# A change to a kernel

A Trainium2 kernel in raw Bass for eight cores. Each change is traced through the code before it is run; then its result is given, and at the end why.

## The inputs

From the reference program:

~~~python
D_MODEL = 1024
BATCH = 4
SEQ = 4096
DEPTH = 1
ATTN_HEADS = 4
ATTN_HEAD_DIM = 64
ATTN_WIDTH = ATTN_HEADS * 2 * ATTN_HEAD_DIM
CONV_WIDTH = D_MODEL // 2
CONV_K = 3
Q_BLOCK = 128
NORM_EPS = 1e-6
LAMBDA_PARAM_STD = 0.1
IN_SPLITS = (
    ATTN_WIDTH,
    ATTN_WIDTH,
    ATTN_WIDTH,
    ATTN_WIDTH,
    CONV_WIDTH,
    CONV_WIDTH,
    CONV_WIDTH,
    CONV_WIDTH,
    D_MODEL,
    D_MODEL,
)
IN_COLS = sum(IN_SPLITS)
kernel_name = "hybrid_diffattn_shortconv_gated_merge"
def setup_inputs(seed: int = 0) -> dict:
    key = jax.random.key(seed)
    ks = jax.random.split(key, 16)
    f32 = jnp.float32
    nrm = lambda k, shape, s: jax.random.normal(k, shape, f32) * s
    return {
        "x": nrm(ks[0], (BATCH, SEQ, D_MODEL), 1.0),
        "w_in": nrm(ks[1], (DEPTH, D_MODEL, IN_COLS), D_MODEL ** -0.5),
        "lambda_q1": nrm(ks[2], (DEPTH, ATTN_HEAD_DIM), LAMBDA_PARAM_STD),
        "lambda_k1": nrm(ks[3], (DEPTH, ATTN_HEAD_DIM), LAMBDA_PARAM_STD),
        "lambda_q2": nrm(ks[4], (DEPTH, ATTN_HEAD_DIM), LAMBDA_PARAM_STD),
        "lambda_k2": nrm(ks[5], (DEPTH, ATTN_HEAD_DIM), LAMBDA_PARAM_STD),
        "subln_gain": 1.0 + nrm(ks[6], (DEPTH, 2 * ATTN_HEAD_DIM), 0.02),
        "conv_w": nrm(ks[7], (DEPTH, CONV_K, CONV_WIDTH), CONV_K ** -0.5),
        "w_attn_o": nrm(ks[8], (DEPTH, ATTN_WIDTH, D_MODEL), ATTN_WIDTH ** -0.5),
        "w_conv_o": nrm(ks[9], (DEPTH, CONV_WIDTH, D_MODEL), CONV_WIDTH ** -0.5),
        "b_merge": nrm(ks[10], (DEPTH, 2 * D_MODEL), 0.01),
        "w_out": nrm(ks[11], (DEPTH, D_MODEL, D_MODEL), D_MODEL ** -0.5),
        "g_pre": 1.0 + nrm(ks[12], (DEPTH, D_MODEL), 0.02),
        "g_post": 1.0 + nrm(ks[13], (DEPTH, D_MODEL), 0.02),
    }
~~~

## The kernel

This version passes the check below. Parts that the changes do not touch are left out, as marked.

~~~python
import contextlib
import math
import ml_dtypes
import numpy as np
import concourse.bass as bass
import concourse.mybir as mybir
from concourse.bass_utils import run_bass_kernel_spmd
F32 = mybir.dt.float32
BF16 = mybir.dt.bfloat16
AF = mybir.ActivationFunctionType
ALU = mybir.AluOpType
D = 1024
KC = 8
# ... lines 14 to 17 left out
LAM_INIT = 0.8 - 0.6 * math.exp(-0.3 * 0)
SLOPES = [2.0 ** (-8.0 * (i + 1) / 4) for i in range(4)]
NPT = 3
NZ = 2
NR = 6
NX, NXN = 6, 4
# ... lines 24 to 36 stand in the diff
BLOCKS.append((2, 0))
NBLK = len(BLOCKS)
def group_units(s):
    def full(j):
        return [(j, [(qb, qb) for qb in range(4)], False)]
    def diag(dl, place=None):
        return [(4 * s + dl, [(qb, qb if place is None else place) for qb in range(dl, 4)], True)]
# ... lines 44 to 50 left out
GROUPS = [(s, h) for one, two in ((3, 0), (2, 1)) for h in range(4) for s in (one, two)]
S_ORDER = [3, 0, 2, 1]
UNITS = []
for g_, (s_, h_) in enumerate(GROUPS):
    gu_ = group_units(s_)
    UNITS += [(g_, s_, h_, u_, k_ == 0, k_ == len(gu_) - 1) for k_, u_ in enumerate(gu_)]
NU = len(UNITS)
NG = len(GROUPS)
# ... lines 59 to 64 stand in the diff
    n, kds = PIECES[p]
    _, s, h, segs, _, _ = UNITS[n]
    at = {}
    for j, cols, _ in segs:
        for qb, cb in cols:
            at[cb] = float(SLOPES[h] * 256.0 * (j - (4 * s + qb if h == 0 else 4 * s + 1.5)))
    runs = []
    for cb in sorted(at):
# ... lines 73 to 79 left out
def av_list(n, kds, masked):
    _, s, h, segs, first, _ = UNITS[n]
    order = []
    for j, cols, dg in segs:
        for k, (qb, cb) in enumerate(cols):
            if (dg and k == 0) == masked:
                order += [(kd, m, qb, cb, j) for kd in kds for m in range(2)]
    if first:
        order.sort(key=lambda x: (2 if x[1] == 0 else 0) + (x[2] == 3) * (1 if x[1] else -1))
    elif h:
        order.sort(key=lambda x: (x[0], x[1]))
    return order
def key_query_steps():
# ... lines 93 to 113 stand in the diff
def deal():
    order = {"pe": [], "act": [], "dve": [], "pool": []}
    clock = {"pe": 0.0, "act": 0.0, "dve": 0.0, "pool": 0.0}
    lag = {"pe": 0.22, "act": 0.13, "dve": 0.13, "pool": 0.15}
    end = {}
    def did(eng, item, cost):
        order[eng].append(item)
        clock[eng] += cost
        end[item] = clock[eng] + lag[eng]
# ... lines 123 to 129 left out
    sides = []
    conv = []
    for q in range(16 + CONV_LAG):
        if q < 16:
            conv += ([("halo", q // 4)] if q % 4 == 0 else []) + [("cc", q // 4, q % 4), ("cx", q // 4, q % 4)]
        if q >= CONV_LAG:
            conv += [("cb", (q - CONV_LAG) // 4, (q - CONV_LAG) % 4), ("zc", (q - CONV_LAG) // 4, (q - CONV_LAG) % 4)]
    kq = [("kq", *x) for x in KQ_LATE]
# ... lines 138 to 144 stand in the diff
    att_done = 0
    vec = []
# ... lines 147 to 175 stand in the diff
            return x
        return None
    while True:
        if (nx["qk"] == len(PIECES) and nx["av"] == len(PIECES) and not avm and len(sides) == NSIDE and cur is None
                and not vec and not pool_q and nx["epi"] == NG and nx["tr"] == NG):
            break
        eng = min(clock, key=lambda k: (clock[k], k))
        now = clock[eng]
        cands = []
        if eng == "pe":
            p = nx["qk"]
            if p < len(PIECES):
                n, kds = PIECES[p]
                prior = []
                for kd in kds:
                    q = p - 1
                    while q >= 0 and kd not in PIECES[q][1]:
                        q -= 1
# ... lines 194 to 200 stand in the diff
            p = nx["av"]
            if p < len(PIECES):
                n = PIECES[p][0]
                g, s, h, segs, first, last = UNITS[n]
                t = when(("exp", p))
                if first and p == PIECES_OF[n][0] and g:
                    t = None if avm or t is None else when(("exp", p), ("epi", g - 1))
                if t is not None:
                    cands.append((t, 2, ("av", p)))
            if avm:
# ... lines 211 to 225 stand in the diff
                PIECES[min(nx["exp"], len(PIECES) - 1)][1][0] - PIECES[min(nx["av"], len(PIECES) - 1)][1][0])
            ahead = side_time / total_side - (att_done / total_att if total_att else 0.0)
            pick = None
            if ready:
                def rank(c):
                    kind = c[2][0]
                    if kind == "qk":
# ... lines 233 to 241 left out
                pick = ready[0][2]
                if pick[0] in ("side", "open") and ahead >= AHEAD_MAX and nx["av"] < len(PIECES):
                    pick = None
            if pick is None:
                times = [c[0] for c in cands if c[0] > now]
                clock["pe"] = max(now + 0.02, min(times + [now + 0.3]))
                continue
# ... lines 249 to 255 stand in the diff
                k = len(av_list(n, kds, False))
                att_done += k / 4.0
                did("pe", pick, 0.0567 * k)
                if n in MASKED and pick[1] == PIECES_OF[n][-1]:
                    avm.append(n)
                if UNITS[n][5] and pick[1] == PIECES_OF[n][-1] and n not in MASKED:
# ... lines 262 to 269 left out
            else:
                if pick[0] == "open":
                    x = pick[1]
                    if x[0] == "kq":
                        kq.pop(0)
                    elif x[0] in ("z", "tr"):
                        nx[x[0]] += 1
                    else:
# ... lines 278 to 283 stand in the diff
                item = ("side", len(sides) - 1, k)
                did("pe", item, cost)
# ... lines 286 to 292 stand in the diff
                    vec.append(("out", len(sides) - 1))
            continue
        if eng == "act":
            p = nx["exp"]
            if p < len(PIECES):
                n = PIECES[p][0]
# ... lines 299 to 329 left out
        if eng == "dve":
            for item in vec:
# ... lines 332 to 380 left out
                elif kind == "tap":
# ... lines 382 to 389 left out
                    cost, rank = (0.49 if k == 2 else 0.75), (1.5 if ("cb", q // 4, q % 4) in sides else TAP_RANK)
                elif kind == "cgate":
                    t = when(("zc_in", item[1]))
                    cost, rank = 0.7, 5
                if t is not None:
                    cands.append((t, rank, item, cost))
            first_out = [x for x in vec if x[0] == "out"]
            cands = [c for c in cands if c[2][0] != "out" or c[2] == first_out[0]]
            ready = [c for c in cands if c[0] <= now]
            if not ready:
                times = [c[0] for c in cands]
                clock["dve"] = max(now + 0.02, min(times + [now + 0.3]))
                continue
            ready.sort(key=lambda c: c[1])
            item, cost = ready[0][2:]
            vec.remove(item)
            did("dve", item, cost)
# ... lines 407 to 413 stand in the diff
                    end["z_in", x[1]] = end[item]
                    vec.append(("zgain", x[1]))
                elif x[0] == "cx":
                    q = 4 * x[1] + x[2]
                    end["cx_in", q] = end[item]
                    pool_q.append(("halo_in", q))
                    vec += [("tap", q, 2), ("tap", q, 1), ("tap", q, 0)]
                elif x[0] == "zc":
                    q = 4 * x[1] + x[2]
# ... lines 423 to 431 stand in the diff
            elif kind == "ms":
                pool_q.append(("rs", item[1]))
                vec += [("gate", item[1], qb) for qb in range(4)]
            continue
        for item in pool_q:
            if item[0] == "halo_in":
                need, cost = [("cx_in", item[1])], 0.4
                if item[1] >= 2:
                    need.append(("tap", item[1] - 2, 0))
            elif item[0] == "rs":
                need, cost = [("ms", item[1])], 1.25
            else:
                need, cost = [], 0.6
            t = when(*need)
            if t is not None:
                cands.append((t, item, cost))
        ready = [c for c in cands if c[0] <= now]
        if not ready:
            times = [c[0] for c in cands]
            clock["pool"] = max(now + 0.02, min(times + [now + 0.3]))
            continue
        item, cost = ready[0][1:]
        pool_q.remove(item)
# ... lines 455 to 463 stand in the diff
        self.seen = {}
    def wait_ge(self, sem, value):
        if self.seen.get(id(sem), 0) < value:
            self.seen[id(sem)] = value
            self.engine.wait_ge(sem, value)
def build_program():
# ... lines 470 to 485 left out
    fsc_d = din("fsc", [128, 8])
# ... lines 487 to 493 stand in the diff
    mask_rank = {n: k + 1 for k, n in enumerate(MASKED)}
    av_rank, group_rank = {}, {}
    for item in order["pe"]:
        if item[0] in ("av", "avm"):
            av_rank[item] = len(av_rank) + 1
            n_ = PIECES[item[1]][0] if item[0] == "av" else item[1]
# ... lines 500 to 505 stand in the diff
        w_order += [32 + j, 40 + j, ("y", j)]
    with contextlib.ExitStack() as st:
        K = 1024
        ARENA_BYTES = 212736
        arena = st.enter_context(nc.sbuf_tensor("arena", [128, ARENA_BYTES // 2], BF16))
        psum = st.enter_context(nc.psum_tensor("psum", [128, 8, 512], F32))
        def reg(off, nbytes, dt):
            assert off + nbytes <= ARENA_BYTES, (off, nbytes)
            a = arena[:, off // 2:(off + nbytes) // 2]
            return a.bitcast(F32) if dt == F32 else a
        def bank(b):
            return psum[:, b, :]
# ... lines 518 to 520 left out
        def take(n):
            nonlocal o
            r = o
            o += (n + 63) // 64 * 64
            return r
# ... lines 526 to 567 left out
        wk = [reg(take(2 * K), 2 * K, BF16).rearrange("p (a b) -> p a b", a=KC) for _ in range(4)]
        wq = [reg(take(2 * K), 2 * K, BF16).rearrange("p (a b) -> p a b", a=KC) for _ in range(4)]
# ... lines 570 to 573 left out
        ring = [reg(a, 2 * K, BF16).rearrange("p (a b) -> p a b", a=KC) for a in [take(2 * K) for _ in range(4)] + late_ring]
        wz_off = take(8 * K)
        wz = reg(wz_off, 8 * K, BF16).rearrange("p (a b) -> p a b", a=KC)
        sz_off = take(4 * K)
        sz = [reg(sz_off + i * 2 * K, 2 * K, F32).rearrange("p (b n) -> p b n", b=4) for i in range(2)]
        gconvT = reg(take(16 * K), 16 * K, BF16).rearrange("p (c t) -> p c t", c=4)
        side_off = o
        ccs = reg(take(2 * K), 2 * K, F32)
        prod = [reg(take(2112), 2080, F32).rearrange("p (b n) -> p b n", b=4) for _ in range(2)]
# ... lines 583 to 588 stand in the diff
        tmp = [reg(v_off + 16 * K + i * 2 * K, 2 * K, F32) for i in range(8)]
        assert side_off + NOS * 4 * K <= ARENA_BYTES
# ... lines 591 to 614 left out
        d_x = [sem(f"x_landed{b}") for b in range(NX)]
# ... lines 616 to 623 left out
        d_ring = [sem(f"ring_landed{i}") for i in range(NR)]
# ... lines 625 to 649 left out
        s_prob = sem("probabilities_stored")
# ... lines 651 to 657 left out
        s_full = sem("side_tile_full")
        s_out = sem("side_tile_taken")
        s_tanh = sem("side_tanh")
# ... lines 661 to 692 left out
        def oacc(m, qb):
            bk, k = (4 + m, qb) if qb < 3 else (6, m)
# ... lines 695 to 699 left out
        def sync_program(engine):
            sp = Once(engine)
            def x_load(n):
# ... lines 703 to 706 left out
                engine.dma_start(out=xring[n % NX][0:rows_of(n), :], in_=x_source(n)).then_inc(d_x[n % NX], 16)
# ... lines 708 to 734 left out
            sp.wait_ge(s_out, NSIDE)
# ... lines 736 to 748 left out
        def tensor_program(engine):
# ... lines 750 to 755 left out
            def transposes(n):
                if n >= NBLK:
                    return
                rows, nb, bk = rows_of(n), n % NXN, n % 2
# ... lines 760 to 767 left out
            def values(n):
                kd, i = BLOCKS[n]
                pe.wait_ge(s_ht, n + 1)
                if n >= 2:
                    pe.wait_ge(s_v, n - 1)
                for kc in range(KC):
                    pe.wait_ge(d_wv[kc // 2], 16)
                    h = hTo[:, kc, i * 128:(i + 1) * 128] if kd == 0 else hTp[(i // 4) % 2][:, kc, (i % 4) * 128:(i % 4 + 1) * 128]
# ... lines 776 to 782 stand in the diff
            tile = 0
            for n in range(NBLK):
                if n < EARLY:
                    values(n)
# ... lines 787 to 791 left out
                for what, kd, t, h in KQ_STEPS[n]:
# ... lines 793 to 796 left out
                    pe.wait_ge((d_wk if what == "k" else d_wq)[h], 16)
# ... lines 798 to 804 left out
            pe.wait_ge(s_kq, len(KQ_EARLY))
            def scores(p):
# ... lines 807 to 813 stand in the diff
                    while q >= 0 and kd not in PIECES[q][1]:
                        q -= 1
                    if q >= 0:
                        pe.wait_ge(s_prob, q + 1)
                    for j, cols, _ in segs:
# ... lines 819 to 826 left out
            def products(n, kds, masked):
# ... lines 828 to 832 left out
                for kd, m, qb, cb, j in av_list(n, kds, masked):
                    acc, bk = oacc(m, qb)
                    if opened.get(bk) != g and g:
                        pe.wait_ge(s_epi, 8 * (g - 1) + {5: 5, 6: 7, 4: 8}[bk])
                    mm = engine.matmul(acc, lhsT=PT[n % NPT][:, 2 * kd + m, cb * 128:(cb + 1) * 128], rhs=V[:, kd * 16 + j, h, :],
                                       start=(opened.get(bk) != g), stop=last, skip_group_check=True)
                    opened[bk] = g
# ... lines 840 to 849 stand in the diff
                    pe.wait_ge(d_wz, 16)
                    qb = k // 2
                    for kc in range(4 * (k % 2), 4 * (k % 2) + 4):
                        i0 = (4 * s + qb) * 128
# ... lines 854 to 860 stand in the diff
                                           start=(k == 0 and kc == 0), stop=(kc == KC - 1), skip_group_check=True)
                elif x[0] == "tr":
                    g = x[1]
                    pe.wait_ge(s_gate, 4 * g + 4)
                    for qb in range(4):
# ... lines 866 to 872 stand in the diff
                    mm.then_inc(s_full, 1)
            for item in order["pe"]:
                if item[0] == "qk":
                    scores(item[1])
                elif item[0] == "av":
                    n, kds = PIECES[item[1]]
                    pe.wait_ge(s_prob, item[1] + 1)
                    products(n, kds, False)
                elif item[0] == "avm":
                    products(item[1], (0, 1), True)
                else:
# ... lines 884 to 897 stand in the diff
                    mm.then_inc(s_gatemm, 1)
                pe.wait_ge(d_ring[(w + 2) % NR], ring_landed(w + 2))
                for br, half in ((0, gattnT), (1, gconvT)):
                    if m >= 2:
                        pe.wait_ge(s_mprod, 2 * (m - 2) + br + 1)
                    if m < 4:
                        if br == 0:
# ... lines 905 to 912 stand in the diff
                    mm.then_inc(s_branch, 1)
            pe.wait_ge(d_wo, 16)
            for n in range(NB):
                i = OUT[n]
                b0 = 2 * (n % 4)
                pe.wait_ge(s_y, 4 * (KC - 1) + S_ORDER.index(i // 4) + 1)
# ... lines 919 to 928 left out
        def scalar_program(engine):
            act = Once(engine)
            def statistics(n):
# ... lines 932 to 934 left out
                act.wait_ge(d_x[b], x_landed(n))
# ... lines 936 to 939 left out
                engine.activation(out=sd0[0:rows, n:n + 1], in_=ss0[0:rows, n:n + 1], func=AF.Sqrt, bias=S_EPSD[0:rows, :],
                                  scale=1.0 / D).then_inc(s_root, 1)
# ... lines 942 to 944 left out
            for n in range(NBLK):
# ... lines 946 to 953 left out
                for what, kd, t, h in KQ_STEPS[n]:
                    act.wait_ge(s_kqmm, tile + 1)
                    engine.copy(out=kq_dst(what, kd, t, h), in_=bank(4 + tile % 4)).then_inc(s_kq, 1)
                    tile += 1
            def exponentials(p):
# ... lines 959 to 965 left out
                ins.then_inc(s_prob, 1)
            def side_tanh(i):
                x = SIDES[i]
                slot = tanh_slot(x)
                users = [k for k in tanh_tiles if k < i and tanh_slot(SIDES[k]) == slot]
                if users:
                    y = SIDES[users[-1]]
                    if y[0] == "z":
                        act.wait_ge(s_out, users[-1] + 1)
# ... lines 975 to 981 stand in the diff
                else:
                    side_tanh(item[1])
            for m in range(NM):
                j = m // 4
                for br in range(2):
                    act.wait_ge(s_gatemm, 2 * m + br + 1)
# ... lines 988 to 990 left out
                    engine.activation(out=tmp[u], in_=bank(4 * (m % 2) + br), func=AF.Tanh, scale=0.5,
                                      bias=bm[:, 8 * br + j:8 * br + j + 1]).then_inc(s_mtanh, 1)
            def out_root(n):
                act.wait_ge(s_eps4, 1)
                engine.activation(out=sdf[:, n:n + 1], in_=ssf[:, n:n + 1], func=AF.Sqrt, bias=S_EPSD, scale=1.0 / D).then_inc(s_oroot, 1)
            for n in range(NB - 1):
                b0 = 2 * (n % 4)
# ... lines 998 to 1003 left out
            b0 = 2 * (n % 4)
# ... lines 1005 to 1013 left out
        def vector_program(engine):
            ve = Once(engine)
            engine.memset(att_t[0:1, 0:128], 1.0).then_inc(s_onerow, 1)
            for half in range(2):
                ve.wait_ge(s_grow, half + 1)
                engine.tensor_copy(out=gpre[:, half * 512:(half + 1) * 512], in_=bank(6 + half)).then_inc(s_gpre, 1)
# ... lines 1020 to 1031 left out
            def store_block(n):
# ... lines 1033 to 1037 left out
                elif kd == 1:
                    dst = hTp[(i // 4) % 2][:, :, (i % 4) * 128:(i % 4 + 1) * 128]
                    if i >= 8:
                        ve.wait_ge(s_kqmm, max(k for k, x in enumerate(KQ_EARLY) if x[0] == "k" and x[1:3] == (1, i // 4 - 2)) + 1)
# ... lines 1042 to 1084 left out
            def mask_diagonals(n):
# ... lines 1086 to 1092 left out
                    mv = mask.unsqueeze(2).broadcast_to([128, 4, w, 128])
                ve.wait_ge(s_prob, PIECES_OF[n][-1] + 1)
# ... lines 1095 to 1101 stand in the diff
                elif x[0] == "z":
                    g = x[1]
                    ve.wait_ge(s_tanh, tanh_rank[i])
                    if g >= NZ:
                        ve.wait_ge(s_gate, 4 * (g - NZ) + 4)
                    engine.scalar_tensor_tensor(out=sz[g % NZ].rearrange("p b n -> p (b n)"), in0=tt[tanh_slot(x)], scalar=1.0, in1=bank(bk),
                                                op0=ALU.add, op1=ALU.mult).then_inc(s_out, 1)
                elif x[0] == "halo":
                    if x[1]:
                        ve.wait_ge(s_halo, 4 * x[1])
                    engine.tensor_copy(out=hcc, in_=bank(bk)[:, 0:32]).then_inc(s_hcopy, 1)
                    ve.wait_ge(s_hcopy, x[1] + 1)
                    engine.tensor_tensor(out=hpair, in0=bank(bk)[:, 32:64].rearrange("p (b n) -> p b n", b=NB),
                                         in1=hcc.rearrange("p (b n) -> p b n", b=NB), op=ALU.mult).then_inc(s_out, 1)
                elif x[0] == "tr":
                    s, h = GROUPS[x[1]]
                    engine.tensor_copy(out=gattnT[:, h, s * 512:(s + 1) * 512], in_=bank_bf16(bk)[:, 0:512]).then_inc(s_out, 1)
                else:
# ... lines 1120 to 1122 left out
                    if x[0] == "cc":
                        engine.tensor_copy(out=ccs, in_=bank(bk)).then_inc(s_out, 1)
                    elif x[0] == "cx":
                        ve.wait_ge(s_out, side_at["cc", c, t] + 1)
                        if q >= 2:
                            ve.wait_ge(s_tap, 3 * (q - 2) + 3)
                        engine.tensor_tensor(out=prod[b][:, :, 2:130], in0=bank(bk).rearrange("p (b n) -> p b n", b=4),
                                             in1=ccs.rearrange("p (b n) -> p b n", b=4), op=ALU.mult).then_inc(s_out, 1)
                    elif x[0] == "cb":
                        ve.wait_ge(s_tap, 3 * q + 3)
                        engine.tensor_tensor(out=utf, in0=bank(bk), in1=utf, op=ALU.mult).then_inc(s_out, 1)
                    else:
                        ve.wait_ge(s_tanh, tanh_rank[i])
                        ve.wait_ge(s_out, side_at["cb", c, t] + 1)
                        if q >= 2:
                            ve.wait_ge(s_cgate, q - 1)
                        engine.tensor_tensor(out=zr[b], in0=bank(bk), in1=utf, op=ALU.mult).then_inc(s_out, 1)
            def tap(q, k):
                c, t = q // 4, q % 4
                b = t % 2
                if k == 2:
                    ve.wait_ge(s_out, side_at["cx", c, t] + 1)
                    if q >= 2:
                        ve.wait_ge(s_out, side_at["zc", (q - 2) // 4, (q - 2) % 4] + 1)
# ... lines 1147 to 1153 left out
            def conv_gate(q):
                c, t = q // 4, q % 4
                ve.wait_ge(s_out, side_at["zc", c, t] + 1)
                engine.scalar_tensor_tensor(out=gconvT[:, c, t * 512:(t + 1) * 512], in0=tt[tanh_slot(("zc", c, t))], scalar=1.0, in1=zr[t % 2],
                                            op0=ALU.add, op1=ALU.mult).then_inc(s_cgate, 1)
# ... lines 1159 to 1194 left out
            def head_gate(g, qb):
# ... lines 1196 to 1198 left out
                if g >= 2:
                    ve.wait_ge(s_full, side_at["tr", g - 2] + 1)
                engine.scalar_tensor_tensor(out=gat[ob][:, qb, :], in0=oraw[ob][:, qb, :], scalar=S_RS[ob][:, qb:qb + 1],
                                            in1=sz[g % NZ][:, qb, :], op0=ALU.mult, op1=ALU.mult).then_inc(s_gate, 1)
            def z_gain(g):
                ve.wait_ge(s_out, side_at["z", g] + 1)
                gv = gainb.unsqueeze(1).broadcast_to([128, 4, 128])
                engine.tensor_tensor(out=sz[g % NZ], in0=sz[g % NZ], in1=gv, op=ALU.mult).then_inc(s_zgain, 1)
# ... lines 1207 to 1225 left out
            for m in range(NM):
                for br in range(2):
                    u = (2 * m + br) % 8
                    ve.wait_ge(s_mtanh, 2 * m + br + 1)
                    ve.wait_ge(s_branch, 2 * m + br + 1)
# ... lines 1231 to 1233 left out
            for n in range(NB - 1):
                b, b0 = n % NOS, 2 * (n % 4)
# ... lines 1236 to 1248 left out
            b, b0 = n % NOS, 2 * (n % 4)
            ve.wait_ge(d_out[b], 16 * (n // NOS))
            for half in range(2):
                cols = slice(half * 512, half * 512 + 512)
                ve.wait_ge(s_osq, n + half + 1)
                engine.tensor_tensor(out=ostage[b][:, cols], in0=bank(b0 + half), in1=gpost[:, cols], op=ALU.mult).then_inc(s_tail, 1)
# ... lines 1255 to 1264 left out
        def gpsimd_program(engine):
            po = Once(engine)
            engine.memset(S_EPSD, EPS).then_inc(s_eps, 1)
            engine.memset(S_NEGH, -0.5).then_inc(s_eps, 1)
            for q in range(4):
                engine.dma_start(out=wv[q], in_=w_wide[0][:, q * 1024:(q + 1) * 1024].rearrange("p (a b) -> p a b", a=2)).then_inc(d_wv[q], 16)
# ... lines 1271 to 1278 stand in the diff
                engine.tensor_copy(out=V[:, kd * 16:kd * 16 + 16, :, 128:130],
                                   in_=fone[:, kd * 8:kd * 8 + 8].rearrange("p (h e) -> p h e", h=4).unsqueeze(1).broadcast_to(
                                       [128, 16, 4, 2])).then_inc(s_ones, 1)
            po.wait_ge(s_normed, NBLK)
            engine.dma_start(out=wz, in_=w_wide[1].rearrange("p (a b) -> p a b", a=KC)).then_inc(d_wz, 16)
            def weight(w):
                src = w_order[w]
                src = w_y[src[1]] if isinstance(src, tuple) else w_chunk[src]
                engine.dma_start(out=ring[w % NR], in_=src.rearrange("p (a b) -> p a b", a=KC)).then_inc(d_ring[w % NR], 16)
            for w in range(4):
                weight(w)
            po.wait_ge(s_vmm, 2 * NB)
            for w in range(4, 6):
                weight(w)
            for item in order["pool"]:
                if item[0] == "halo_in":
                    q = item[1]
                    c, t = q // 4, q % 4
                    po.wait_ge(s_out, side_at["halo", c] + 1)
                    if q >= 2:
                        po.wait_ge(s_tap, 3 * (q - 2) + 3)
                    engine.tensor_copy(out=prod[t % 2][:, :, 0:2], in_=hpair[:, 4 * t:4 * t + 4, :]).then_inc(s_halo, 1)
                elif item[0] == "rs":
                    g = item[1]
                    ob = g % 2
                    po.wait_ge(s_ms, 2 * g + 2)
                    if g >= 2:
                        po.wait_ge(s_gate, 4 * (g - 2) + 4)
                    engine.tensor_tensor(out=S_RS[ob], in0=S_MS[ob], in1=S_NEGH, op=ALU.pow).then_inc(s_rs, 1)
                    po.wait_ge(s_rs, 2 * g + 1)
# ... lines 1309 to 1316 stand in the diff
            for m in range(NM):
                j, t = m // 4, S_ORDER[m % 4]
                u = (2 * m) % 8
# ... lines 1320 to 1326 stand in the diff
            engine.memset(S_EPSD, 4.0 * EPS).then_inc(s_eps4, 1)
            for n in range(NB - 2):
                b = n % NOS
                po.wait_ge(d_xres[b], 16 * (n // NOS + 1))
                po.wait_ge(s_oscale, n + 1)
                engine.tensor_tensor(out=ostage[b], in0=ostage[b], in1=xres[b], op=ALU.add).then_inc(s_oadd, 1)
        with nc.Block() as block:
            @block.sync
            def _(engine):
                sync_program(engine)
            @block.scalar
            def _(engine):
                scalar_program(engine)
            @block.tensor
            def _(engine):
                tensor_program(engine)
            @block.vector
            def _(engine):
                vector_program(engine)
            @block.gpsimd
            def _(engine):
# ... lines 1348 to 1393 left out
        per_r.append((mask, f.reshape(128, 8), np.ascontiguousarray(np.stack([hi, lo], axis=3).reshape(128, 16))))
# ... lines 1395 to 1404 left out
        in_maps.append(dict(x_perm=x_perm, x_halo=x_halo.reshape(32, D), mask=per_r[r][0], fsc=per_r[r][1], fone=per_r[r][2],
                            **shared))
# ... lines 1407 to 1413 left out
~~~

## The check

Each version is built for the chip and then run in the instruction-level simulator with its race detector on. The run must end, and the outputs must be finite and agree with the reference within bounds. A version can fail by a data race, a semaphore race, a deadlock, NaN or inf, wrong values, a read of memory that it has not written, or a refusal by the build. The simulator fills memory that was never written with NaN and refuses most reads of bytes that still belong to an earlier tile.

## Change 1, to the kernel above

~~~diff
--- before.py
+++ after.py
@@ -24,13 +24,14 @@
 NOS = 4
 EARLY = 10
 PIECE_KDS = ((0,), (1,))
-KQ_FIRST = True
 Z_AHEAD = 0
 PACE = 0.3
-BACKLOG = 3.5
+BACKLOG = 3
 AHEAD_MAX = 0.5
 CONV_LAG = 1
 TAP_RANK = 5
+WHOLE_OF = (1, 1)
+KQ_QUOTA = 0.85
 BLOCKS = []
 for t_ in range(4):
     BLOCKS += [(0, 4 * t_ + d_) for d_ in range(4)] + [(1, 4 * t_ + d_) for d_ in range(4)]
@@ -59,6 +60,8 @@
 PIECES = [(n, kds) for n in range(NU) for kds in PIECE_KDS]
 PIECES_OF = [[p for p, (n, _) in enumerate(PIECES) if n == u] for u in range(NU)]
 MASKED = [n for n in range(NU) if any(dg for _, _, dg in UNITS[n][3])]
+def whole(n):
+    return n % WHOLE_OF[1] < WHOLE_OF[0]
 def ncols(n):
     return sum(len(cols) for _, cols, _ in UNITS[n][3])
 def exp_calls(p):
@@ -93,21 +96,29 @@
     waiting, steps, quota = [], [[] for _ in range(NBLK)], 0.0
     for n in range(NBLK):
         kd, i = BLOCKS[n]
-        quota += 0.0 if n < 4 else 1.0 if kd == 1 else 2.0
+        quota += 0.0 if n < 4 else KQ_QUOTA
         while quota >= 1.0 and waiting and n < NBLK - 1:
             quota -= 1.0
             steps[n].append(waiting.pop(0))
         if kd == 2:
-            waiting.sort(key=lambda x: (x[3], x[0] != "q"))
-            while waiting[0][3] == 0:
-                steps[n].append(waiting.pop(0))
+            steps[n] += waiting
         elif i % 4 == 3:
-            waiting += [("k", kd, i // 4, h) for h in range(4)]
-            if kd == 1:
-                waiting += [("q", 0, i // 4, h) for h in range(4)]
-    return steps, waiting
-KQ_STEPS, KQ_LATE = key_query_steps()
+            t = i // 4
+            if kd == 0:
+                waiting.append(("k", 0, t, 0))
+            else:
+                waiting += [("k", 1, t, h) for h in range(4) if t < 3 or h == 0] + [("q", 0, t, 0)]
+    return steps
+def late_tiles():
+    out = []
+    for h in range(1, 4):
+        out += [("k", 1, 3, h)] + [("k", 0, t, h) for t in range(4)] + [("q", 0, t, h) for t in S_ORDER]
+    return out
+KQ_STEPS, KQ_LATE = key_query_steps(), late_tiles()
 KQ_EARLY = [x for step in KQ_STEPS for x in step]
+KQ_RING = {("k", 2): 0, ("q", 2): 1, ("k", 3): 2, ("q", 3): 3}
+CONV_W = 4
+MERGE_W = 20
 SIDE_STEPS = {"kq": 8, "z": 8, "halo": 2, "cc": 8, "cx": 8, "cb": 8, "zc": 8, "tr": 1}
 SIDE_MM = {"kq": 0.2155, "z": 0.228, "halo": 0.22, "cc": 0.2155, "cx": 0.2155, "cb": 0.2155, "zc": 0.2155, "tr": 0.23}
 NSIDE = len(KQ_LATE) + 2 * NG + 4 + 4 * 16
@@ -138,7 +149,8 @@
     nx = {"qk": 0, "av": 0, "exp": 0, "z": 0, "tr": 0, "mask": 0, "epi": 0, "w": 0, "conv": 0}
     avm = []
     cur = None
-    bank_free = 0.0
+    bank_free = {7: 0.0}
+    banks = []
     total_side = sum(SIDE_STEPS[x[0]] * SIDE_MM[x[0]] for x in kq + conv) + NG * (1.83 + 0.23)
     total_att = sum(ncols(n) for n in range(NU))
     side_time = 0.0
@@ -147,29 +159,30 @@
     tanhs = []
     pool_q = []
     wneed = {"cc": 0, "cx": 1, "cb": 2, "zc": 3}
-    for w in range(6):
-        end["w", w] = -20.0
-    nx["w"] = 6
+    for w in range(NR):
+        end["w", w] = 7.0 + w
+    end["wz"] = 6.0
     def av_of_unit(n):
         out = [("av", p) for p in PIECES_OF[n]]
         return out + ([("avm", n)] if n in MASKED else [])
     def side_pick(now):
         g = UNITS[min(PIECES[min(nx["qk"], len(PIECES) - 1)][0], NU - 1)][0]
-        if kq and KQ_FIRST:
-            return kq[0]
         if nx["tr"] < NG and all(("gate", nx["tr"], qb) in end for qb in range(4)) and end["gate", nx["tr"], 3] <= now + 0.1:
             return ("tr", nx["tr"])
         z = nx["z"]
-        if z < NG and (z <= g + Z_AHEAD) and (z < NZ or ("gate", z - NZ, 3) in end):
+        if z < NG and (z <= g + Z_AHEAD) and (z < NZ or ("gate", z - NZ, 3) in end) and now >= end["wz"]:
             return ("z", z)
+        if kq:
+            w = KQ_RING.get((kq[0][1], kq[0][4]))
+            return kq[0] if w is None or end["w", w] <= now else None
         if nx["conv"] < len(conv):
             x = conv[nx["conv"]]
             if x[0] == "halo":
                 if x[1] and ("halo_in", 4 * x[1] - 1) not in end:
                     return None
-                ws = (4 * x[1], 4 * x[1] + 1)
+                ws = (CONV_W + 4 * x[1], CONV_W + 4 * x[1] + 1)
             else:
-                ws = (4 * x[1] + wneed[x[0]],)
+                ws = (CONV_W + 4 * x[1] + wneed[x[0]],)
             t = when(*[("w", w) for w in ws])
             if t is None or t > now:
                 return None
@@ -194,7 +207,9 @@
                     if q >= 0:
                         prior.append(("exp", q))
                 _, s, h, segs, first, last = UNITS[n]
-                late = [x for x in KQ_LATE if x[3] == h]
+                if p == PIECES_OF[n][0] and len(PIECES_OF[n]) == 2 and p and whole(n):
+                    prior.append(("exp", p - 1))
+                late = [x for x in KQ_LATE if x[3] == h and (x[0] == "k" or x[2] == s)]
                 t = when(*prior, *[("sideout", "kq", *x) for x in late])
                 if t is not None:
                     cands.append((t, 0, ("qk", p)))
@@ -211,15 +226,16 @@
                 t = when(("mask", avm[0]))
                 if t is not None:
                     cands.append((t, 1.5, ("avm", avm[0])))
-            x = None
+            if len(bank_free) == 1 and nx["exp"] == len(PIECES):
+                bank_free.update({b: end["exp", len(PIECES) - 1] for b in range(4)})
             if cur is not None:
                 cands.append((0.0, 1, ("side",)))
-            elif now >= bank_free:
+            elif now >= min(bank_free.values()):
                 x = side_pick(now)
                 if x is not None:
                     cands.append((0.0, 1, ("open", x)))
-            elif bank_free < 1e8:
-                cands.append((bank_free, 9, None))
+            elif min(bank_free.values()) < 1e8:
+                cands.append((min(bank_free.values()), 9, None))
             ready = [c for c in cands if c[0] <= now and c[2]]
             backlog = sum(len(av_list(*PIECES[p], False)) for p in range(nx["av"], nx["exp"]) if end["exp", p] <= now) / 8.0
             slack = (PIECES[min(nx["exp"], len(PIECES) - 1)][0] - PIECES[min(nx["av"], len(PIECES) - 1)][0]) + 0.5 * (
@@ -249,7 +265,8 @@
             if pick[0] == "qk":
                 n, kds = PIECES[pick[1]]
                 nx["qk"] += 1
-                did("pe", pick, len(kds) * (0.04 + 0.0535 * ncols(n)))
+                mode = 0.0 if order["pe"] and order["pe"][-1][0] == "qk" else 0.21
+                did("pe", pick, mode + len(kds) * 0.0535 * ncols(n))
             elif pick[0] == "av":
                 n, kds = PIECES[pick[1]]
                 nx["av"] += 1
@@ -278,6 +295,8 @@
                         nx["conv"] += 1
                     cur = [x, 0]
                     sides.append(x)
+                    banks.append(min(bank_free, key=lambda b: (bank_free[b], -b)))
+                    bank_free[banks[-1]] = 1e9
                 x, k = cur
                 cost = SIDE_MM[x[0]]
                 side_time += cost
@@ -286,7 +305,6 @@
                 cur[1] += 1
                 if cur[1] == SIDE_STEPS[x[0]]:
                     cur = None
-                    bank_free = 1e9
                     end["full", len(sides) - 1] = end[item]
                     if x[0] in ("z", "zc"):
                         tanhs.append(len(sides) - 1)
@@ -407,7 +425,7 @@
             kind = item[0]
             if kind == "out":
                 x = sides[item[1]]
-                bank_free = end[item]
+                bank_free[banks[item[1]]] = end[item]
                 if x[0] == "kq":
                     end[("sideout", *x)] = end[item]
                 elif x[0] == "z":
@@ -423,9 +441,9 @@
                     end["zc_in", q] = end[item]
                     vec.append(("cgate", q))
                 if x[0] in wneed and x[2] == 3:
-                    w = 4 * x[1] + wneed[x[0]] + 6
-                    if w < 24:
-                        pool_q.append(("w", w))
+                    pool_q.append(("w", CONV_W + 4 * x[1] + wneed[x[0]] + NR))
+                if x[0] == "kq" and x[4] > 1 and x == ("kq", *[y for y in KQ_LATE if (y[0], y[3]) == (x[1], x[4])][-1]):
+                    pool_q.append(("w", KQ_RING[x[1], x[4]] + NR))
             elif kind == "epi":
                 vec += [("sq", item[1], qb) for qb in range(4)] + [("ms", item[1])]
                 nx["epi"] += 1
@@ -455,9 +473,9 @@
         did("pool", item, cost)
         if item[0] == "w":
             end[item] += 7.0
-    return order, sides, clock
+    return order, sides, banks
 def tanh_slot(x):
-    return x[1] % 2 if x[0] == "z" else x[2] % 2
+    return 2 + x[1] % 2 if x[0] == "z" else x[2] % 2
 class Once:
     def __init__(self, engine):
         self.engine = engine
@@ -487,7 +505,7 @@
     fone_d = din("fone", [128, 16], BF16)
     w_y = din("w_y", [KC, 128, KC * 128])
     out_own = nc.dram_tensor("out_own", [NOWN, D], F32, kind="ExternalOutput").ap()
-    order, SIDES, _ = deal()
+    order, SIDES, SIDE_BANK = deal()
     side_at = {x: i for i, x in enumerate(SIDES)}
     tanh_tiles = [i for i, x in enumerate(SIDES) if x[0] in ("z", "zc")]
     tanh_rank = {i: k + 1 for k, i in enumerate(tanh_tiles)}
@@ -500,6 +518,8 @@
             group_rank[UNITS[n_][0]] = len(av_rank)
     unit_rank = [max([av_rank["av", p] for p in PIECES_OF[n]] + ([av_rank["avm", n]] if n in MASKED else [])) for n in range(NU)]
     w_order = []
+    for h in (2, 3):
+        w_order += [4 + h, h]
     for c in range(4):
         w_order += [20 + c, 24 + c, 16 + c, 28 + c]
     for j in range(KC):
@@ -583,6 +603,7 @@
         ut = [reg(take(2 * K), 2 * K, F32).rearrange("p (b n) -> p b n", b=4) for _ in range(2)]
         tt = [reg(take(2 * K), 2 * K, F32) for _ in range(2)]
         zr = [reg(take(2 * K), 2 * K, F32) for _ in range(2)]
+        tt += [reg(take(2 * K), 2 * K, F32) for _ in range(2)]
         assert o <= ARENA_BYTES, o
         yT = reg(kt_off, 32 * K, BF16).rearrange("p (j t) -> p j t", j=KC)
         wo = reg(v_off, 16 * K, BF16).rearrange("p (j n) -> p j n", j=KC)
@@ -776,7 +797,10 @@
                     mm = engine.matmul(bank(2 + n % 2), lhsT=h, rhs=wv[kc // 2][:, kc % 2, :], start=(kc == 0), stop=(kc == KC - 1))
                 mm.then_inc(s_vmm, 1)
             def kq_step(what, kd, t, h, bk, kc):
-                w = wk[h] if what == "k" else wq[h]
+                if (what, h) in KQ_RING and (what, kd, t, h) in KQ_LATE:
+                    w = ring[KQ_RING[what, h]]
+                else:
+                    w = wk[h] if what == "k" else wq[h]
                 rhs = hTo[:, kc, t * 512:(t + 1) * 512] if kd == 0 else hTp[t % 2][:, kc, :]
                 return engine.matmul(bank(bk), lhsT=w[:, kc, :], rhs=rhs, start=(kc == 0), stop=(kc == KC - 1))
             transposes(0)
@@ -807,7 +831,7 @@
                 n, kds = PIECES[p]
                 _, s, h, segs, _, _ = UNITS[n]
                 for what, kd, t, hh in KQ_LATE:
-                    if hh == h:
+                    if hh == h and (what == "k" or t == s):
                         pe.wait_ge(s_out, side_at["kq", what, kd, t, hh] + 1)
                 for kd in kds:
                     q = p - 1
@@ -840,10 +864,16 @@
                 mm.then_inc(s_av, 1)
             def side_step(i, k):
                 x = SIDES[i]
-                bk = 7
-                if k == 0 and i:
-                    pe.wait_ge(s_out, i)
+                bk = SIDE_BANK[i]
+                if k == 0:
+                    earlier = [j for j in range(i) if SIDE_BANK[j] == bk]
+                    if earlier:
+                        pe.wait_ge(s_out, earlier[-1] + 1)
+                    elif bk < 4:
+                        pe.wait_ge(s_prob, len(PIECES))
                 if x[0] == "kq":
+                    if (x[1], x[4]) in KQ_RING:
+                        pe.wait_ge(d_ring[KQ_RING[x[1], x[4]]], 16)
                     mm = kq_step(*x[1:], bk, k)
                 elif x[0] == "z":
                     s, h = GROUPS[x[1]]
@@ -854,7 +884,7 @@
                         mm = engine.matmul(bank(bk)[:, qb * 128:(qb + 1) * 128], lhsT=hTo[:, kc, i0:i0 + 128], rhs=wz[:, kc, h * 128:(h + 1) * 128],
                                            start=(qb == 0 and kc == 0), stop=(kc == KC - 1), skip_group_check=True)
                 elif x[0] == "halo":
-                    w = 4 * x[1] + k
+                    w = CONV_W + 4 * x[1] + k
                     pe.wait_ge(d_ring[w % NR], ring_landed(w))
                     for kc in range(KC):
                         mm = engine.matmul(bank(bk)[:, 32 * k:32 * k + 32], lhsT=ring[w % NR][:, kc, :], rhs=hTh[:, kc, :],
@@ -866,7 +896,7 @@
                         mm = engine.transpose(bank_bf16(bk)[:, qb * 128:(qb + 1) * 128], gat[g % 2][:, qb, :], identb)
                 else:
                     c, t = x[1:]
-                    w = 4 * c + ("cc", "cx", "cb", "zc").index(x[0])
+                    w = CONV_W + 4 * c + ("cc", "cx", "cb", "zc").index(x[0])
                     pe.wait_ge(d_ring[w % NR], ring_landed(w))
                     mm = engine.matmul(bank(bk), lhsT=ring[w % NR][:, k, :], rhs=hTo[:, k, t * 512:(t + 1) * 512], start=(k == 0), stop=(k == KC - 1))
                 if k == SIDE_STEPS[x[0]] - 1:
@@ -884,14 +914,19 @@
                     side_step(*item[1:])
             pe.wait_ge(s_prob, len(PIECES))
             pe.wait_ge(s_epi, 8 * NG)
+            def side_taken(bk):
+                if bk in SIDE_BANK:
+                    pe.wait_ge(s_out, max(i for i, b in enumerate(SIDE_BANK) if b == bk) + 1)
             for m in range(NM):
                 j, t = m // 4, S_ORDER[m % 4]
                 b0 = 4 * (m % 2)
-                w = 16 + 3 * j
+                w = MERGE_W + 3 * j
                 if m >= 2:
                     pe.wait_ge(s_mtanh, 2 * (m - 2) + 2)
                 for br in range(2):
                     pe.wait_ge(d_ring[(w + br) % NR], ring_landed(w + br))
+                    if m < 2:
+                        side_taken(b0 + br)
                     for kc in range(KC):
                         mm = engine.matmul(bank(b0 + br), lhsT=ring[(w + br) % NR][:, kc, :], rhs=hTo[:, kc, t * 512:(t + 1) * 512],
                                            start=(kc == 0), stop=(kc == KC - 1))
@@ -905,8 +940,8 @@
                             pe.wait_ge(s_out, max(side_at["tr", g] for g in range(NG) if GROUPS[g][0] == t) + 1)
                         else:
                             pe.wait_ge(s_cgate, 12 + t + 1)
-                    if m == 1 and br == 1:
-                        pe.wait_ge(s_out, NSIDE)
+                    if m < 2:
+                        side_taken(b0 + 2 + br)
                     for c in range(4):
                         mm = engine.matmul(bank(b0 + 2 + br), lhsT=ring[(w + 2) % NR][:, 4 * br + c, :], rhs=half[:, c, t * 512:(t + 1) * 512],
                                            start=(c == 0), stop=(c == 3))
@@ -975,7 +1010,7 @@
                     else:
                         act.wait_ge(s_cgate, 4 * y[1] + y[2] + 1)
                 act.wait_ge(s_full, i + 1)
-                engine.activation(out=tt[slot], in_=bank(7), func=AF.Tanh, scale=0.5).then_inc(s_tanh, 1)
+                engine.activation(out=tt[slot], in_=bank(SIDE_BANK[i]), func=AF.Tanh, scale=0.5).then_inc(s_tanh, 1)
             for item in order["act"]:
                 if item[0] == "exp":
                     exponentials(item[1])
@@ -1095,7 +1130,7 @@
                 engine.tensor_tensor(out=pv, in0=pv, in1=mv, op=ALU.min).then_inc(s_mask, 1)
             def take_side(i):
                 x = SIDES[i]
-                bk = 7
+                bk = SIDE_BANK[i]
                 ve.wait_ge(s_full, i + 1)
                 if x[0] == "kq":
                     engine.tensor_copy(out=kq_dst(*x[1:]), in_=bank(bk)).then_inc(s_out, 1)
@@ -1271,8 +1306,8 @@
             for h in range(4):
                 po.wait_ge(d_x[2 + h], 16)
                 engine.dma_start(out=wk[h], in_=w_chunk[4 + h].rearrange("p (a b) -> p a b", a=KC)).then_inc(d_wk[h], 16)
-            for h in range(4):
-                po.wait_ge(d_x[h], 32)
+            for h in range(2):
+                po.wait_ge(d_x[2 * h], 32)
                 engine.dma_start(out=wq[h], in_=w_chunk[h].rearrange("p (a b) -> p a b", a=KC)).then_inc(d_wq[h], 16)
             po.wait_ge(d_const, 96)
             for kd in range(2):
@@ -1309,8 +1344,12 @@
                     engine.tensor_tensor(out=S_RS[ob], in0=S_RS[ob], in1=S_R[ob][:, 0:4], op=ALU.mult).then_inc(s_rs, 1)
                 else:
                     w = item[1]
-                    c, k = (w - NR) // 4, (w - NR) % 4
-                    po.wait_ge(s_full, side_at[("cc", "cx", "cb", "zc")[k], c, 3] + 1)
+                    if w - NR < CONV_W:
+                        last_tile = [i for i, x in enumerate(SIDES) if x[0] == "kq" and KQ_RING.get((x[1], x[4])) == w - NR][-1]
+                        po.wait_ge(s_full, last_tile + 1)
+                    else:
+                        c, k = (w - NR - CONV_W) // 4, (w - NR) % 4
+                        po.wait_ge(s_full, side_at[("cc", "cx", "cb", "zc")[k], c, 3] + 1)
                     weight(w)
             po.wait_ge(s_av, len(av_rank))
             engine.dma_start(out=wo, in_=wo_r.rearrange("p (j n) -> p j n", j=KC)).then_inc(d_wo, 16)
@@ -1320,7 +1359,7 @@
                 po.wait_ge(s_mprod, 2 * m + 2)
                 engine.tensor_tensor(out=yT[:, j, t * 512:(t + 1) * 512], in0=tmp[u], in1=tmp[u + 1], op=ALU.add).then_inc(s_y, 1)
                 if m % 4 == 3:
-                    for w in range(16 + 3 * j + NR, 16 + 3 * j + NR + 3):
+                    for w in range(MERGE_W + 3 * j + NR, MERGE_W + 3 * j + NR + 3):
                         if w < len(w_order):
                             po.wait_ge(s_branch, 2 * m + 2)
                             weight(w)
~~~

### Trace

1. The hunks in order.
- Constants: KQ_FIRST goes; BACKLOG, WHOLE_OF, KQ_QUOTA change planning only.
- `key_query_steps` and `late_tiles` re-split early and late key/query tiles. KQ_RING, CONV_W=4 and MERGE_W=20 renumber the weight ring.
- `deal`: several side banks (7, then 0–3), new order, new weight-load items.
- `tanh_slot`: z uses slots 2 and 3; `tt` grows by two 2 KiB tiles.
- `w_order`: four key/query chunks are put in front.
- `kq_step`: late tiles of heads 2 and 3 read `ring`.
- `scores`: waits for late q only where t == s.
- `side_step`, `take_side`, `side_tanh`: bank from SIDE_BANK, with per-bank s_out waits.
- Merge: `side_taken` replaces the NSIDE wait.
- Pool: wq loaded only for h = 0, 1; ring reloads for w 6–9; merge loads renumbered.

2. Early split, by hand. Quota adds 0.85 from n = 4. n=5 pops k(0,0,0). n=7 appends k(1,0,0..3) and q(0,0,0). n=8 has quota 3.25 and pops three; n=9 pops k(1,0,3); n=11 pops q(0,0,0). n=16 has 4.05 and pops k(1,1,0..3). n=24 pops k(1,2,·), n=25 q(0,2,0), n=28 k(0,3,0). n=32 takes the remaining k(1,3,0) and q(0,3,0). That is 21 tiles. Does `store_block` deadlock on hTp reuse? Block (1,8) is n=20 and waits for k(1,0,3), issued at n=9; block (1,12) is n=28 and waits for a tile of n=16. Both are earlier, so no cycle. Late k(1,3,h) reads hTp[1], which still holds t=3.

3. Late list: for h = 1, 2, 3, one k(1,3,h), four k(0,t,h), four q(0,t,h): 27. Together with the 21 early tiles that is 48 = 32 k + 16 q, so every tile is produced once.

4. Ring numbering. w_order is [6,2,7,3], that is wk2, wq2, wk3, wq3, matching KQ_RING 0..3. Conv occupies 4..19, merge starts at 20. Reloads: key/query 6..9, conv 4+4c+k+6 = 10..25, merge from 26. No w is missed or doubled. Slot 0's reload w=6 waits on s_full of the last k tile of head 2, after which no tile reads it; the PE waits `d_ring[...] >= 16` for w=0. Slots agree.

5. Side banks. Does a second open bank break s_out counting? The PE finishes one side tile at a time, and DVE takes only `first_out[0]`, so s_out is i+1 after tile i. The first use of bank 0–3 waits `s_prob >= len(PIECES)`, when every exponential has read its scores; reuse waits `earlier[-1] + 1`. ACT's read by tanh is covered because the z and zc takes wait s_tanh before they increment s_out. Order stays acyclic: `bank_free` holds 1e9 until the take has been planned.

6. Tanh slots. z now meets only z in slots 2 and 3, and zc only zc in 0 and 1; the s_out or s_cgate wait on the previous user closes both. `tt` costs 4 KiB; the arena total cannot be formed from the printed lines.

7. Merge. m=0 uses banks 0–3 and m=1 banks 4–7; `side_taken` waits for the last take on each of 0, 1, 2, 3, 7, and s_epi covers 4–6. The halves wait for their own tr takes or s_cgate. This closes.

8. Weight operands of late tiles. For heads 2 and 3 `side_step` has the new `pe.wait_ge(d_ring[KQ_RING[x[1], x[4]]], 16)`. For head 1 the key (what,1) is not in KQ_RING, so `kq_step` takes `wk[h]` or `wq[h]`, and neither `side_step` nor `kq_step` (printed whole) waits for anything about them. Who orders those reads?
- wk[1]: k(1,0,1) is early, popped at n=8, and its step does `pe.wait_ge((d_wk if what == "k" else d_wq)[h], 16)`. Covered on the same queue.
- wq[1]: early q tiles are q(0,t,0) only, by step 2. So the only d_wq wait made there is on d_wq[0].

9. Did the old code cover it? There `waiting += [("q", 0, i // 4, h) for h in range(4)]` at n=7 with quota 1 or 2 a block put q of every head for t=0 into the early loop, so d_wq[0..3] were all awaited there and late tiles needed no wait. The new split removes that wait for head 1 while head 1 still reads wq[1] in q(0,3,1), the first such late tile. A hidden wait on all four d_wq in the early section would instead hang, since wq[2] and wq[3] are no longer loaded.

10. Is wq[1] ordered indirectly? Pool issues its DMA after `po.wait_ge(d_x[2], 32)` and then continues to wait on d_const, s_normed and others; none of the printed waits is on d_wq[1]. By themselves, Pool's later compute semaphores therefore prove issue, not landing. A z tile before q(0,3,1) waits d_wz, whose DMA is a later one on the Pool queue. The Trainium skill (DMA: Bandwidth & Descriptors) says two DMAs on one queue are not ordered for a dependent reader and names the first DMA's own completion semaphore as the ordering an author has. The same page states that a semaphore increment lands after every earlier write of that SDMA engine, so on silicon d_wz may in practice imply it; whether the race detector credits this is not shown.

11. Values: the load is issued long before the late read, so stale data or NaN in the run is improbable; what remains is a pair, DMA write of wq[1] against PE read, with no wait on d_wq[1] between them.

12. Weighing. Ring numbering, banks, tanh slots, hTp reuse and merge all close. The one open place is wq[1], read by the late q tiles of head 1 with no wait on d_wq[1]. It holds on every schedule, as the plan never puts a q tile of head 1 in the early loop. The forecast is a data race report, with some doubt left by the d_wz wait on the same queue.

Verdict before the run: it fails with a data race (chance of passing: 27 in 100).

### Result

The version failed with a data race.

~~~text
RaceCondition: Single-core race (core 0)
WRITE(arena) without proper synchronization with prior op READ(arena) which is DVE instruction #274, but this WRITE is only synchronized with DVE instructions through #273.
Prior Instruction I-8854 : DVE TensorScalarPtr out=[dt.float32@arena_set+48928:[[53184, 128], [1, 512]]] in=[dt.float32@arena_set+47872:[[53184, 128], [130, 4], [1, 128]], dt.float32@arena_set+864:[[53184, 128], [1, 1]], dt.float32@arena_set+48928:[[53184, 128], [1, 512]]] op0=AluOpType.mult reverse0=False op1=AluOpType.add reverse1=False apply_transpose=False is_tensor_scalar_addr=False is_scalar_tensor_tensor=True is_tensor_tensor_scan=False negate_second_output=False  update:S[s_taps_done]++1
Current Instruction I-10063 :  PL TensorCopy out=[dt.float32@arena_set+47872:[[53184, 128], [130, 4], [1, 2]]] in=[dt.float32@arena_set+1168:[[53184, 128], [1, 8]]]  update:S[s_halo_placed]++1
~~~

## Trying a fix

The Pool write is a halo copy into `prod[0]`; the unordered read is a DVE tap at its column 0, so k = 0, an even q. The copy follows DVE only through #273; the tap is #274. Pool waits `s_tap` for `3 * (q - 2) + 3`, which counts taps: it means tap (q-2, 0) only if every tap of q-2 comes before any of q-1. `deal` enforces that for "out" items only. Planned results become available 0.13 after an item; likely each tap needs its predecessor, so a ready tap of the next tile slips between. Several `bank_free` banks let two tiles' taps be pending together, and the count arrives early. The repair can supply tap order; restricting `cands` serves every `s_tap` wait, those of `prod` and `utf` included. Separately, step 8's head 1 weights get their own landing wait.

~~~diff
--- before.py
+++ after.py
@@ -414,4 +414,6 @@
             first_out = [x for x in vec if x[0] == "out"]
             cands = [c for c in cands if c[2][0] != "out" or c[2] == first_out[0]]
+            first_tap = [x for x in vec if x[0] == "tap"]
+            cands = [c for c in cands if c[2][0] != "tap" or c[2] == first_tap[0]]
             ready = [c for c in cands if c[0] <= now]
             if not ready:
@@ -875,4 +877,6 @@
                     if (x[1], x[4]) in KQ_RING:
                         pe.wait_ge(d_ring[KQ_RING[x[1], x[4]]], 16)
+                    else:
+                        pe.wait_ge((d_wk if x[1] == "k" else d_wq)[x[4]], 16)
                     mm = kq_step(*x[1:], bk, k)
                 elif x[0] == "z":
~~~

`vec` receives taps as (q, 2), (q, 1), (q, 0) in tile order, so with only its first tap eligible, `s_tap` = 3q + 3 again proves tap (q, 0). No tap needs a later tile's tap, so planning should not stall. The added PE wait asks for 16 on loads Pool issues before any side tile, for heads 0 and 1 only. What remains is risk in the reshuffled plan and in left-out waits: another count that assumes an order, or an arrangement that deadlocks. Chance of passing: 77 in 100.

The patched version passed the check.

The run confirms that the two edits together bring no report; neither was tested alone, and the patched version was not run on a chip. Holding taps in queue order cures the count and gives up taking a later tile's ready tap first. That each tap needs its predecessor was a guess at left-out lines. That several banks brought two tiles' taps together was not shown either: `deal` adds banks 0 to 3 only once every exponential is planned, and with one bank two tiles' taps can be pending as well. The printed lines do not tell which part of the new plan moved the tap. "for heads 0 and 1 only" is false: `KQ_LATE` holds heads 1 to 3, so the new wait serves head 1 alone.

## Why change 1 failed

A count proves that one particular instruction is done only where the order of the counted instructions is fixed, or where the count cannot be reached without that instruction. In the kernel before the change the planned timing probably kept taps in order, incidentally; a single bank does not force it, since a tap reads `prod` and not the bank. A chip could be harmed: nothing else printed orders Pool's write with DVE's read, and the Trainium skill (the big-picture page) says engines run in parallel, synchronised only by semaphores.

The trace in hindsight. The forecast before the run named the right kind of failure by a wrong cause: steps 8 to 12 blame wq[1]. Step 12's "The one open place is wq[1]" is false: `s_tap` was open. Step 5 relied on `first_out[0]`, which holds "out" items alone, for s_out and did not ask the same of s_tap. Step 6 trusts the `s_cgate` count without checking its order, though that one holds: every "cgate" item has the same rank and comes due in tile order. No run reported wq[1], and the patched version waits for it explicitly, so its pass does not tell whether that wait was needed. The early split, the 21, 27 and 48 tiles and the ring numbers recount correctly.

To carry over. When a planner change can alter the order in which an engine's instructions are issued, check every wait that uses a running count, such as `3 * (q - 2) + 3`, against whether the planner still issues that kind of instruction in the assumed order.
